# A change to a kernel

A Trainium2 kernel in raw Bass. Each change is traced through the code before it is run; then its result is given, and at the end why.

## The inputs

From the reference program:

~~~python
D_MODEL = 1024
BATCH = 1
SEQ = 2048
DEPTH = 1
CTX_LEN = 256
GRID_W = 64
D_MIX = D_MODEL
HEAD_DIM = 64
D_POOL = D_MIX // 4
D_RWKV = (D_MIX - D_POOL) // 2
D_HGRN = D_MIX - D_POOL - D_RWKV
POOL_WINDOWS = (2, 4, 8, 16)
N_POOL_GROUPS = len(POOL_WINDOWS)
POOL_GROUP = D_POOL // N_POOL_GROUPS
H_RWKV = D_RWKV // HEAD_DIM
H_HGRN = D_HGRN // HEAD_DIM
LORA_W = 64
LORA_A = 64
N_DIR = 2
HGRN_CHUNK = 32
D_RWKV_IN = 3 * D_RWKV + N_DIR * (LORA_W + LORA_A)
D_IN = D_POOL + D_RWKV_IN + 2 * D_HGRN + N_DIR * D_HGRN + D_MIX
ALPHA = float((2 * DEPTH) ** 0.25)
BETA = float((8 * DEPTH) ** -0.25)
LN_EPS = 1e-5
GN_EPS = 64e-5
RMS_EPS = 1e-6
DEPTH_2 = 2
INNER = D_MODEL
A_WIDTH = INNER // 2
B_WIDTH = INNER - A_WIDTH
B_HEADS = B_WIDTH // HEAD_DIM
B_KV_HEADS = B_HEADS // 4
KV_WIDTH = B_KV_HEADS * HEAD_DIM
CONV_WIDTH = 31
Q_BLOCK = 128
ROPE_THETA = 10000.0
C_WIDTH = INNER // 2
C_GROUPS = 4
C_GROUP_DIM = C_WIDTH // C_GROUPS
D_WIDTH = INNER - C_WIDTH
NA_ROWS = 8
def setup_inputs(seed=0):
    out = dict(first_inputs(seed))
    for name, value in second_inputs(seed + 1).items():
        if name != "x":
            out[name + "_2"] = value
    return out
def setup_inputs(seed=0):
    import zlib
    import numpy as np
    out = dict(_drawn_inputs(seed))
    spreads = {}
    factors = {'ctx': 3.826,
     'c_ctx': 3.764,
     'mod_b': 3.835,
     'pool_scale': 4.452,
     'rwkv_w_up': 3.406,
     'rwkv_a0': 8.0,
     'rwkv_gn_g': 7.727,
     'rwkv_gn_b': 8.0,
     'hgrn_norm_g': 7.279,
     'ln_b': 2.872,
     'ctx_2': 4.484,
     'ab_b_ada_2': 8.0,
     'ab_norm_g_2': 8.0,
     'ab_conv_b_2': 8.0,
     'ab_ln_g_2': 8.0,
     'ab_ln_b_2': 8.0,
     'ab_q_norm_g_2': 8.0,
     'ab_k_norm_g_2': 8.0,
     'cd_b_ada_2': 8.0,
     'cd_norm_g_2': 6.981,
     'cd_rpb_2': 8.0}
    for name, (base, spread) in spreads.items():
        noise = np.random.default_rng([zlib.crc32(name.encode()), seed]).standard_normal(out[name].shape)
        drawn = base * np.exp(spread * noise) if base else spread * noise
        out[name] = jnp.asarray(drawn.astype(out[name].dtype))
    for name, factor in factors.items():
        out[name] = (out[name] * factor).astype(out[name].dtype)
    return out
~~~

## The kernel

This version passes the check below. Parts that the changes do not touch are left out, as marked.

~~~python
from contextlib import ExitStack
import numpy as np
import concourse.bass as bass
from concourse import mybir
from concourse.alu_op_type import AluOpType as ALU
F32 = mybir.dt.float32
F32R = mybir.dt.float32r
ACT = mybir.ActivationFunctionType
AX = mybir.AxisListType.X
ds = bass.ds
P = 128
D = 1024
KT = D // P
SEQ = 2048
CTX = 256
T = SEQ + CTX
NT = 512
HD = 64
# ... lines 19 to 26 left out
    def sb(self, name, shape, dt=F32):
        return self.ctx.enter_context(self.nc.sbuf_tensor(f"{self.name}_{name}", list(shape), dt))
    def banks(self, n):
        return [self.ctx.enter_context(self.nc.psum_tensor(f"{self.name}_bank{i}", [P, NT], F32)) for i in range(n)]
    def sem(self, name):
        self.all_sems.append(self.nc.alloc_semaphore(f"{self.name}_{name}"))
        return self.all_sems[-1]
    def sems(self, name, n):
        return [self.sem(f"{name}{i}") for i in range(n)]
class Chain:
    def __init__(self, eng, sem):
        self.eng, self.sem, self.done, self.base, self.n = eng, sem, 0, 0, 0
    def body(self, i, per):
        self.per, self.base, self.n = per, self.done + i * per, 0
    def end(self, count):
        assert self.n == self.per, (self.n, self.per)
        self.done += count * self.per
        self.base, self.n = self.done, 0
    def __call__(self, ins):
        ins.then_inc(self.sem, 1)
        self.n += 1
        self.eng.wait_ge(self.sem, self.base + self.n)
# ... lines 49 to 116 left out
def project_rwkv(nc, s, hT, wv, out, chunks_lat, first_part, row0, shift, w0, w_up, a0, a_up, k_k, k_a, r_k, head_ones, seg, R, E, bonusT, saved):
    W = 2 * P
    NI = MT_R * CH // 2
    ITEMS = [divmod(i, CH // 2) for i in range(NI)]
    TILES = [row0 + 9, row0 + 10] + [row0 + x for m in range(MT_R) for x in (m, 3 + m, 6 + m)]
# ... lines 122 to 124 left out
    LEAD = 6
    CHUNKS = chunks_lat + [(SEQ, CTX)]
    NO = 3
# ... lines 128 to 150 left out
    sg, cum, t2 = ([s.sb(f"{x}{d}", [P, W]) for d in range(2)] for x in ("sg", "cum", "t2"))
# ... lines 152 to 156 left out
    eps_col, sgm = s.sb("eps", [P, 1]), s.sb("sgm", [P, W])
    side = [s.ctx.enter_context(nc.psum_tensor(f"{s.name}_side{x}", [P, NT], F32)) for x in range(3)]
    const_in, eps_set, prm_ready = s.sem("const_in"), s.sem("eps_set"), s.sem("prm_ready")
    raw_in, lora_in, padded, step, fronted = (s.sem(x) for x in ("raw_in", "lora_in", "padded", "step", "fronted"))
    kk_ready, sq_ready, xw_ready, tw_ready, saved_out = (s.sem(x) for x in ("kk_ready", "sq_ready", "xw_ready", "tw_ready", "saved_out"))
    side_full, root, gates, cum_ready, exps = (s.sem(x) for x in ("side_full", "root", "gates", "cum_ready", "exps"))
    arrays_ready, stored, bon_ready, bon_full, bon_sum, bon_out = (
        s.sem(x) for x in ("arrays_ready", "stored", "bon_ready", "bon_full", "bon_sum", "bon_out"))
    def halves(x):
        return x[:].rearrange("p (c t) -> p c t", t=P)
# ... lines 167 to 461 left out
def norm_project(nc, name, x_lat, x_ctx, mod, gain, w, out, groups, ident, eps, later=(), conv=None, rwkv=None):
    NLAT, NCTX = SEQ // P, CTX // P
    TILES = [(x_lat, n, 0, n * P) for n in range(NLAT)] + [(x_ctx, n, 1, SEQ + n * P) for n in range(NCTX)]
    N = len(TILES)
    MC = 384
    PIECES = [(l, c * MC) for l in range(len(later)) for c in range(3 * D // MC)][:12]
    NX = 2 if later else 3
    CHUNKS = [(c * NT, NT) for c in range(SEQ // NT)] + [(SEQ, CTX)]
    with ExitStack() as ctx:
# ... lines 471 to 481 left out
        if later:
# ... lines 483 to 486 left out
            NO = 1
        else:
            weights = weight_tiles()
            w_sb, w_part, w_full, w_high, w_split = weights
            NO = 3
# ... lines 492 to 504 left out
            idn = s1.sb("idn", [P, P])
# ... lines 506 to 518 left out
                w_sb, eo = [hf[0]], [s1.sb("eo", [P, NT])]
# ... lines 520 to 533 left out
            const_in, fac_ready, chain = s1.sem("const_in"), s1.sem("fac_ready"), s1.sem("chain")
# ... lines 535 to 823 left out
        if conv:
            conv_w, conv_b, conv_out = conv
            K, R, HALF = conv_w.shape[0], conv_w.shape[0] // 2, SEQ // 2
# ... lines 827 to 842 left out
        with nc.Block() as block:
# ... lines 844 to 965 left out
            def _(act):
                def store_chunk(k):
                    n, c = divmod(k, 5)
                    t0, cnt = CHUNKS[c]
# ... lines 970 to 1001 left out
def out_project(nc, name, yT, zT, w, parts, kind, gain, bias):
# ... lines 1003 to 1005 left out
    with ExitStack() as ctx:
# ... lines 1007 to 1035 left out
        with nc.Block() as block:
# ... lines 1037 to 1086 left out
            def _(pe):
                def products(u, k):
                    for h in range(2):
                        mm = split_product(nc, ps[2 * u + h][:], [a[:, k, :] for a in m_part[u]],
                                           [a[:, k, h * NT:(h + 1) * NT] for a in w_part], k == 0, k == KT - 1)
                    return mm
# ... lines 1093 to 1118 left out
            def _(dve):
                link = Chain(dve, chain)
# ... lines 1121 to 1172 left out
class Pooling:
    ROWS, W = SEQ // HD, HD
# ... lines 1175 to 1177 left out
        self.nc, self.PT, self.w, self.scale, self.inv_count, self.yT = nc, PT, w, scale, inv_count, yT
# ... lines 1179 to 1183 left out
        self.zeroed, self.const_in, self.u_in = s.sem("zeroed"), s.sem("const_in"), s.sems("u_in", 2)
# ... lines 1185 to 1202 left out
    def vector(self, dve):
        link = Chain(dve, self.chain)
# ... lines 1205 to 1242 left out
D_R = 384
MT_R = D_R // P
CH = T // P
# ... lines 1246 to 1251 left out
def rwkv_scan(nc, R, E, masks, levels, eye, ident, YR):
    C = HD
    NG = MT_R
    NU = 2 * NG
    NCX, NLT = CTX // P, SEQ // P
    NS = NCX + NLT
    LV = 6
# ... lines 1259 to 1261 left out
    CHUNKS = [slice(c * C, (c + 1) * C) for c in range(2)]
    LANES = [(cp, h) for h in range(2) for cp in range(2)]
    PHASES = [(w, b) for b in range(1, LV) for w in "zn"] + [("x", 0), ("p", 0), ("f", 0), ("s", 0)]
    AHEAD = {1: 0, 3: 1, 5: 2, 7: 3, 9: 4, 10: 5}
    PRODS, EVACS = 15, 14
    with ExitStack() as ctx:
# ... lines 1268 to 1271 left out
        W = [[s.sb(f"W{b}{g}", [P, 2, 2, P]) for g in range(NG)] for b in range(2)]
# ... lines 1273 to 1277 left out
        mk = s.sb("mk", [P, 2, 5, C])
        lv = s.sb("lv", [P, 2, LV, P])
        ey = s.sb("ey", [P, P])
        idn = s.sb("idn", [P, P])
# ... lines 1282 to 1286 left out
        const_in, zeroed = s.sem("const_in"), s.sem("zeroed")
# ... lines 1288 to 1303 left out
        with nc.Block() as block:
# ... lines 1305 to 1479 left out
            def _(act):
                act.wait_ge(const_in, 16 * 5)
                def front(k, b, u):
                    act.wait_ge(tl_full, k * (2 * NU) + (b * NU + u + 1))
                    nc.scalar.copy(TK[b][u // 2][:, K_AL:K_V + 1, u % 2, :], tb[:]).then_inc(tl_done, 1)
                def phase(k, b, emit, w, lev, g):
                    made = k * (2 * PRODS) + b * PRODS
                    if w == "z":
                        act.wait_ge(prod[g], made + 2 * lev - 1)
                        n = 2 if lev == 1 else 1
                        nc.scalar.copy(TK[b][g][:, K_Z:K_Z + n, :, :].rearrange("p a u t -> p (a u t)"), db[g][:, 0:n * 2 * P]).then_inc(evac[g], 1)
# ... lines 1491 to 1493 left out
                    elif w == "p":
                        act.wait_ge(prod[g], made + 13)
                        nc.scalar.copy(GY[g][:].rearrange("p c u a k -> p c (u a k)"), gram[:, :, 0:2 * P]).then_inc(gy_done[g], 1)
# ... lines 1497 to 1500 left out
            def _(dve):
# ... lines 1502 to 1504 left out
                def front(k, b, u):
# ... lines 1506 to 1509 left out
                    nc.vector.tensor_tensor(dst, src, mk[:, u % 2, :, :].unsqueeze(1).broadcast_to([P, 2, 5, C]), ALU.mult).then_inc(m4_done, 1)
                def phase(k, b, emit, w, lev, g):
                    made = k * (2 * PRODS) + b * PRODS
                    d = db[g]
                    if w == "n":
                        dve.wait_ge(prod[g], made + 2 * lev)
                        lo = 0 if lev < LV - 1 else 1
                        wt = W[b][g][:, :, lo:, :]
                        nc.vector.tensor_tensor(wt, wt, d[:].rearrange("p (u a t) -> p u a t", u=2, a=2)[:, :, lo:, :], ALU.subtract).then_inc(evac[g], 1)
# ... lines 1519 to 1534 left out
                        if n and emit:
                            dve.wait_ge(y_out[g], k * 64 + (b - 1) * 32)
                            st = nc.vector.tensor_tensor(Y[g][:], d[:, 0:2 * P].rearrange("p (u c t) -> p u c t", u=2, c=2),
                                                         GY[g][:, :, :, 1, :].rearrange("p c u t -> p u c t"), ALU.add)
                        st.then_inc(evac[g], 1)
# ... lines 1540 to 1546 stand in the diff
    HU = HALF // P
    PHASES = [(m, d) for m in range(MT_R) for d in range(2)]
    NP = len(PHASES)
    WALK = [sorted(range(CH), key=lambda c: step_of(d, c)) for d in range(2)]
    NU = NP * CH
    ORDER = ((0, 1), (1, 0))
# ... lines 1553 to 1568 stand in the diff
        S = [s.sb(f"S{u}", [P, HD]) for u in range(6)]
        Y = [s.sb(f"Y{u}", [P, HALF]) for u in range(2)]
        sc = [ctx.enter_context(nc.psum_tensor(f"hg_sc{u}", [P, 2, NT], F32)) for u in range(2)]
# ... lines 1572 to 1581 stand in the diff
        y_kept, y_added, y_out = s.sem("y_kept"), s.sem("y_added"), s.sems("y_out", 2)
        def runs(d):
# ... lines 1584 to 1590 stand in the diff
            return p, n, m, d, WALK[d][n]
        def latents(g):
            p, n = divmod(g, CH)
            return p * NLT + max(0, n - NCX) if g > 0 else 0
        def side(a, j):
            x = (a + j) % 2
            return slice(x * HD, (x + 1) * HD)
        def spot(a, j):
            x = a * PAIRS + j // 2
            return slice(x * HD, (x + 1) * HD)
        with nc.Block() as block:
            @block.sync
# ... lines 1603 to 1613 stand in the diff
                    sp.dma_start(q[m % 2][:], PT[m * P + q0:m * P + q0 + P, 0:SEQ]).then_inc(qv_in[m % 2], 16)
                    sp.dma_start(v[m % 2][:], PT[m * P + i0:m * P + i0 + P, :]).then_inc(qv_in[m % 2], 16)
                load_z(0)
                load_qv(0)
                sp.dma_start(mk[:], masks).then_inc(const_in, 16)
                sp.dma_start(idn[:], ident).then_inc(const_in, 16)
                sp.dma_start(ones[:], head_ones).then_inc(const_in, 16)
                load_z(1)
                for p, (m, d) in enumerate(PHASES):
# ... lines 1623 to 1625 left out
                        load_qv(m + 1)
                    for w, t0 in enumerate(runs(d) if d else ()):
                        sp.wait_ge(y_added, m * NLT + (w + 1) * HU)
                        sp.dma_start(YH[m * P:(m + 1) * P, t0:t0 + HALF], Y[t0 // HALF][:]).then_inc(y_out[t0 // HALF], 16)
                for w in range(2):
# ... lines 1631 to 1663 stand in the diff
                    pool.wait_ge(k_ready, p + 1)
# ... lines 1665 to 1712 stand in the diff
                        act.wait_ge(y_prod, latents(g - NK + 1))
                    act.wait_ge(t_prod, g + 1)
                    nc.scalar.copy(KI[g % NK][:].rearrange("p a t -> p (a t)"), tb[g % 2][:, 0:3 * P]).then_inc(t_evac, 1)
                def keep(g):
                    p, n, m, d, c = unit(g)
                    w = c // HU
                    act.wait_ge(y_prod, latents(g + 1))
                    if c % HU == 0:
# ... lines 1721 to 1802 stand in the diff
                    dve.wait_ge(sc_prod, g + 1)
# ... lines 1804 to 1810 stand in the diff
                        x = nc.vector.scalar_tensor_tensor(new[:], S[(2 * g + i) % 6][:], ec[p % 2][:, at:at + 1], kv, ALU.mult, ALU.add)
                    x.then_inc(states, 1)
                def mask(g):
                    p, n, m, d, c = unit(g)
                    if g >= 2:
                        dve.wait_ge(y_prod, latents(g - 1))
                    pattern = mk[:, d:d + 1, :].broadcast_to([P, 2, MC])
                    nc.vector.tensor_tensor(PR[g % 2][:], sc[g % 2][:, :, 0:MC], pattern, ALU.mult).then_inc(pr_ready, 1)
                def add(g):
                    p, n, m, d, c = unit(g)
                    t = c * P % HALF
                    out = Y[c // HU][:, t:t + P].rearrange("p (a t) -> p a t", a=2)
                    if n == NCX:
                        dve.wait_ge(same_added, 2 * (m + 1))
                    dve.wait_ge(y_prod, latents(g + 1))
                    nc.vector.tensor_tensor(out, yb[:, :, 0:HD], out, ALU.add).then_inc(y_added, 1)
                def times_v(p, i):
                    m = PHASES[p][0]
                    t = slice(i * NT, (i + 1) * NT)
                    dve.wait_ge(same_prod, 4 * m + i + 1)
                    nc.vector.tensor_tensor(k[p % 2][:, t], yb[:, i % 2, :], v[m % 2][:, t], ALU.mult).then_inc(same_evac, 1)
                def add_same(p, w):
                    m = PHASES[p][0]
# ... lines 1834 to 1884 stand in the diff
                        chunk, ra = slice(c * P + a * HD, c * P + (a + 1) * HD), slice(a * HD, (a + 1) * HD)
                        nc.tensor.matmul(tb[g % 2][ra, 0:P], ke[p % 2][:, chunk], idn[:], start=True, stop=True)
                    for a in range(2):
                        chunk = slice(c * P + a * HD, c * P + (a + 1) * HD)
                        for x in range(2):
                            last = nc.tensor.matmul(tb[g % 2][x * HD:(x + 1) * HD, (1 + a) * P:(2 + a) * P], v[m % 2][:, chunk], idn[:], start=True, stop=True)
                    last.then_inc(t_prod, 1)
                def front(g):
# ... lines 1893 to 1896 left out
                        pe.wait_ge(pr_ready, latents(g - 1))
                    for a in range(2):
                        for h in range(2):
                            ra, rh = slice(a * HD, (a + 1) * HD), slice(h * HD, (h + 1) * HD)
                            last = nc.tensor.matmul(sc[g % 2][rh, a, MC:MC + HD], KI[g % NK][ra, 0, rh], KI[g % NK][ra, 1 + a, rh], start=True, stop=True)
# ... lines 1902 to 1908 stand in the diff
                                    rh = slice(h * HD, (h + 1) * HD)
                                    t = (c * P + a * HD) % HALF
                                    tl = slice(t, t + HD)
                                    last = nc.tensor.matmul(sc[g % 2][side(a, j), h, spot(a, j)], LVL[w][rh, j, tl], LVL[w][rh, j, tl], start=True, stop=True)
                    last.then_inc(sc_prod, 1)
# ... lines 1914 to 1920 stand in the diff
                        pe.wait_ge(same_evac, 4 * (m + 1))
                    elif m:
                        pe.wait_ge(y_added, m * NLT)
                    for i, a in enumerate(ORDER[d]):
# ... lines 1925 to 1928 left out
                def back(g):
# ... lines 1930 to 1937 left out
                    last.then_inc(y_prod, 1)
                def same(p, i):
                    m = PHASES[p][0]
                    if i < 2:
                        pe.wait_ge(same_ready, m + 1)
                        pe.wait_ge(y_kept, (m + 1) * NLT)
# ... lines 1944 to 1965 left out
def head_norm(nc, name, items, mean_ones, gather, spread, rope=None, before=None, later=None):
    with ExitStack() as ctx:
        s = Scope(nc, ctx, name)
        WMAX = max(it["w"] for it in items)
        NI, SLOTS, W, NG = len(items), 3, SEQ // 8, 8
# ... lines 1971 to 1973 left out
        for it in items:
            if not any(it["gain"] is x for x in gains):
                gains.append(it["gain"])
        which = [next(j for j, x in enumerate(gains) if x is it["gain"]) for it in items]
# ... lines 1978 to 1989 left out
        MC = 384
# ... lines 1991 to 1998 left out
        const_in, set_up, folded = s.sem("const_in"), s.sem("set_up"), s.sem("folded")
# ... lines 2000 to 2002 left out
        spreaded, scaled, normed, turned, rotated, partial = (s.sem(n) for n in ("spread", "scaled", "normed", "turned", "rotated", "partial"))
# ... lines 2004 to 2006 left out
        def count(n, key):
# ... lines 2008 to 2010 left out
        with nc.Block() as block:
# ... lines 2012 to 2064 left out
            def _(dve):
                def add(n):
                    it, u = items[n], n % SLOTS
                    if it["b"] is not None:
                        dve.wait_ge(a_in[u], 16 * loads(n))
                        nc.vector.tensor_tensor(a[u][:, 0:it["w"]], a[u][:, 0:it["w"]], b[u][:, 0:it["w"]], ALU.add).then_inc(sums, 1)
# ... lines 2071 to 2079 left out
                def scale(n):
# ... lines 2081 to 2200 left out
class Conformer:
    CHUNKS = [(c * NT, NT) for c in range(4)] + [(SEQ, CTX)]
# ... lines 2203 to 2218 left out
        for c, (t0, n) in enumerate(self.CHUNKS):
# ... lines 2220 to 2297 left out
    def gate(self, act, c):
# ... lines 2299 to 2304 left out
        t0 = self.CHUNKS[c][0]
# ... lines 2306 to 2334 left out
def attention(nc, QK, VT, ident, tops, yT, row0):
    NK = T // P
    SC = HD ** -0.5
    BLOCKS = [(kv, pair, c * NT, NT, range(NK)) for kv in range(2) for pair in range(2) for c in range(SEQ // NT)]
# ... lines 2339 to 2342 left out
    TILES = [sum(len(x[4]) for x in BLOCKS[:b]) for b in range(NB + 1)]
    TOPS = []
    for b, (_, _, q0, nq, _) in enumerate(BLOCKS):
# ... lines 2346 to 2366 left out
        for n, part in enumerate(parts if b + 1 < NB else ()):
# ... lines 2368 to 2372 left out
    with ExitStack() as ctx:
        s = Scope(nc, ctx, "at")
        idn, one = s.sb("idn", [P, P]), s.sb("one", [P, HD])
# ... lines 2376 to 2395 left out
        const_in, filled, k_in, v_in = s.sem("const_in"), s.sem("filled"), s.sems("k_in", 2), s.sem("v_in")
# ... lines 2397 to 2409 left out
        with nc.Block() as block:
            @block.sync
            def _(sp):
                def load_q(b):
                    kv, pair, q0, n, _ = BLOCKS[b]
# ... lines 2415 to 2434 left out
                def store(b):
                    kv, pair, q0, n, _ = BLOCKS[b]
# ... lines 2437 to 2460 left out
            def _(pe):
                def scores(t):
# ... lines 2463 to 2465 left out
                    keys = slice(kt * P, (kt + 1) * P)
# ... lines 2467 to 2605 left out
            def _(pool):
# ... lines 2607 to 2614 left out
                def add(t):
                    b = next(b for b in range(NB) if TILES[b] <= t < TILES[b + 1])
                    n, j = width(b), t - TILES[b]
                    pool.wait_ge(exp_done, t + 1)
                    if j == 0:
                        return
                    added[0] = t + 1
                    if j == 1:
                        if b >= 2:
                            pool.wait_ge(z_full, b - 1)
                        if lows[0]:
                            pool.wait_ge(q_low, lows[0])
                        a = nc.gpsimd.tensor_tensor(acc[b % 2][:, 1, 0:n], pr[(t - 1) % 4][:, 1, 0:n], pr[t % 4][:, 1, 0:n], ALU.add)
                        a.then_inc(sum_b, 2)
                    else:
                        pool.wait_ge(sum_b, t)
                        if lows[0]:
                            pool.wait_ge(q_low, lows[0])
                        nc.gpsimd.tensor_tensor(acc[b % 2][:, 1, 0:n], acc[b % 2][:, 1, 0:n], pr[t % 4][:, 1, 0:n], ALU.add).then_inc(sum_b, 1)
                def scale(b):
# ... lines 2635 to 2687 left out
                def add(t):
                    b = next(b for b in range(NB) if TILES[b] <= t < TILES[b + 1])
                    n, j = width(b), t - TILES[b]
                    if j == 0:
                        return
                    dve.wait_ge(exp_done, t + 1)
                    if j == 1:
                        if b >= 2:
                            dve.wait_ge(z_full, b - 1)
                        nc.vector.tensor_tensor(acc[b % 2][:, 0, 0:n], pr[(t - 1) % 4][:, 0, 0:n], pr[t % 4][:, 0, 0:n], ALU.add).then_inc(sum_a, 2)
                    else:
                        dve.wait_ge(sum_a, t)
                        nc.vector.tensor_tensor(acc[b % 2][:, 0, 0:n], acc[b % 2][:, 0, 0:n], pr[t % 4][:, 0, 0:n], ALU.add).then_inc(sum_a, 1)
# ... lines 2701 to 2738 left out
def fourier(nc, PT, w, dft_c, dft_l, yT):
# ... lines 2740 to 2745 left out
    with ExitStack() as ctx:
# ... lines 2747 to 2755 left out
        const_in, cw_prod, cw_ready = (s.sem(n) for n in ("const_in", "cw_prod", "cw_ready"))
        fin, dl_in = s.sems("fin", 4), s.sems("dl_in", 2)
        ab_prod, ab_out, chain, folded = (s.sem(n) for n in ("ab_prod", "ab_out", "chain", "folded"))
        y_prod, y_out, stored = s.sem("y_prod"), s.sem("y_out"), s.sem("stored")
        with nc.Block() as block:
            @block.sync
            def _(sp):
                fv = PT[0:G * P, 0:SEQ].rearrange("(g p) t -> p g t", p=P)
                def load_unit(u):
                    gh, j = UNITS[u]
                    for q in range(NQ):
                        t0 = (2 * q + j) * P
# ... lines 2768 to 2833 left out
            def _(dve):
                link = Chain(dve, chain)
# ... lines 2836 to 2881 left out
def neighbours(nc, QKV, rpb, one_hot, ident, yT, row0):
    NH, QT, ROW = 8, SEQ // P, 64
    R, NDC, NDD = 8, 31, 16
# ... lines 2885 to 2887 left out
    def window(j):
        lo = min(max(2 * j - 4, 0), SEQ // ROW - R)
        inner = 2 <= j < QT - 2
        return lo, R + inner, lo - 2 * j + R - 1, inner
    with ExitStack() as ctx:
# ... lines 2893 to 2895 left out
        idn = s.sb("idn", [P, P])
        rp = s.sb("rp", [64, NH, NDD])
        raw = s.sb("raw", [P, 64])
        const_in, filled, rp_ready, prod, taken = (s.sem(n) for n in ("const_in", "filled", "rp_ready", "prod", "taken"))
# ... lines 2900 to 2926 left out
        def slots(j):
            lo, rows, _, _ = window(j)
# ... lines 2929 to 2933 left out
        with nc.Block() as block:
# ... lines 2935 to 2954 left out
            def _(pe):
                def scores(n):
                    p, j = STEPS[n]
                    lo, rows, _, _ = window(j)
# ... lines 2959 to 3039 left out
            def _(dve):
                def add(n):
                    p, j = STEPS[n]
                    lo, rows, d0, inner = window(j)
                    dve.wait_ge(s_full, n + 1)
                    if n >= 2:
                        dve.wait_ge(exp_ready, 2 * n - 2)
                    table = bi[:, 2 * p:2 * p + 2, :, :] if inner else bt[:, 2 * p:2 * p + 2, d0:d0 + R, :]
                    table = table.rearrange("p h d w -> p h (d w)")
                    nc.vector.tensor_tensor(sw[n % 2][:, :, 0:NT], win[:, 0, :, :], table[:, :, 0:NT], ALU.add).then_inc(added, 1)
# ... lines 3050 to 3075 left out
                def scale(n):
# ... lines 3077 to 3121 left out
            def _(act):
# ... lines 3123 to 3137 left out
                def take(n, h):
# ... lines 3139 to 3142 left out
                    nc.scalar.copy(pt[n % 2][:, h, 4:4 + w, :].rearrange("p a b -> p (a b)"), tb[:, 0:w * P]).then_inc(tb_out, 1)
                def keep_values(p, t):
# ... lines 3145 to 3148 left out
                    nc.scalar.copy(v[p % 2][:, g[0]:g[-1] + 1, :].rearrange("p a b -> p (a b)"), ta[:, 0:len(g) * P]).then_inc(v_ready, 1)
# ... lines 3150 to 3176 left out
def program(nc, a, out):
# ... lines 3178 to 3180 left out
    pT1, pT2, pT3 = scratch("pT1", (33 * P, T)), scratch("pT2", (22 * P, T)), scratch("pT3", (24 * P, T))
    y1, y2, y3 = (scratch(f"y{i}", (D, T)) for i in range(3))
    R, E = scratch("rwkv_chunks", (CH, MT_R, 2, P, 5, P)), scratch("rwkv_ends", (P, 6, 2 * CH))
    bonus, YR, YH = scratch("bonus", (D_R, SEQ)), scratch("y_rwkv", (2, D_R, SEQ)), scratch("y_hgrn", (D_R, SEQ))
    x1, x2, c2, qk = scratch("x1", (SEQ, D)), scratch("x2", (SEQ, D)), scratch("c2", (CTX, D)), scratch("qk", (5 * P, T))
    modulation(nc, [(a["c"], a["c_ctx"], a["mod_w"][0], a["mod_b"][0], mods[0])])
    later = [(a["c_2"], a["c_ctx_2"], a["ab_w_ada_2"][0], a["ab_b_ada_2"][0], mods[1]),
             (a["c_2"], a["c_ctx_2"], a["cd_w_ada_2"][0], a["cd_b_ada_2"][0], mods[2])]
    rwkv = (2, *[a[n][0] for n in ("rwkv_shift", "rwkv_w0", "rwkv_w_up", "rwkv_a0", "rwkv_a_up", "rwkv_k_k", "rwkv_k_a", "rwkv_r_k")],
# ... lines 3190 to 3196 stand in the diff
        items.append(dict(w=SEQ, a=YR[0, r, :], b=YR[1, r, :], center=1, eps=64e-5, gain=a["rwkv_gn_g"][0, r],
                          bias=a["rwkv_gn_b"][0, r], plus=bonus[r, :], rotate=0, out=y1[(2 + m) * P:(3 + m) * P, 0:SEQ]))
        items.append(dict(w=SEQ, a=YH[r, :], b=None, center=0, eps=1e-6, gain=a["hgrn_norm_g"][0, r],
                          bias=None, plus=None, rotate=0, out=y1[(5 + m) * P:(6 + m) * P, 0:SEQ]))
    head_norm(nc, "hn", items, a["head_mean"], a["head_gather"], a["head_spread"], None,
# ... lines 3202 to 3215 left out
    gates = mods[1]
# ... lines 3217 to 3304 left out
~~~

## The check

Each version is built for the chip and then run in the instruction-level simulator with its race detector on. The run must end, and the outputs must be finite and agree with the reference within bounds. A version can fail by a data race, a semaphore race, a deadlock, NaN or inf, wrong values, a read of memory that it has not written, or a refusal by the build. The simulator fills memory that was never written with NaN and refuses most reads of bytes that still belong to an earlier tile.

## Change 1, to the kernel above

~~~diff
--- before.py
+++ after.py
@@ -1540,7 +1540,7 @@
                 for u in range(NU):
                     front(0, 0, u)
                 scan(lambda k, b, emit: walk(k, b, emit, phase, front))
-def hgrn(nc, PT, q0, i0, z0, seg, masks, ident, head_ones, YH):
+def hgrn(nc, PT, q0, i0, z0, masks, ident, head_ones, YH):
     LV = 6
     HALF = SEQ // 2
     NLT, NCX = SEQ // P, CTX // P
@@ -1553,16 +1553,18 @@
     LEAD, NK = 3, 5
     PAIRS = LV // 2
     MC = 2 * PAIRS * HD
-    SPAN = T // 2
+    REGIONS = (slice(0, HALF), slice(HALF, SEQ), slice(SEQ, T))
+    BLOCKS = [T >> (j + 1) for j in range(LV - 1)]
+    STARTS = [sum(BLOCKS[:j]) for j in range(LV)]
     with ExitStack() as ctx:
         s = Scope(nc, ctx, "hg")
         q, v = [s.sb(f"q{u}", [P, SEQ]) for u in range(2)], [s.sb(f"v{u}", [P, T]) for u in range(2)]
-        z, cum, cumk = s.sb("z", [P, T]), s.sb("cum", [P, T]), s.sb("cumk", [P, T])
+        f, fb = [s.sb(f"f{u}", [P, T]) for u in range(2)], [s.sb(f"fb{u}", [P, STARTS[-1]]) for u in range(2)]
         k, ke = [s.sb(f"k{u}", [P, T]) for u in range(2)], [s.sb(f"ke{u}", [P, T]) for u in range(2)]
         qe = [s.sb(f"qe{u}", [P, SEQ]) for u in range(2)]
         ec = [s.sb(f"ec{u}", [P, 2 * CH]) for u in range(2)]
         LVL = [s.sb(f"lv{u}", [P, LV, HALF]) for u in range(2)]
-        sgm, mk, idn = s.sb("sgm", [P, T]), s.sb("mk", [P, 2, MC]), s.sb("idn", [P, P])
+        mk, idn = s.sb("mk", [P, 2, MC]), s.sb("idn", [P, P])
         ones = s.sb("ones", [P, P])
         KI = [s.sb(f"KI{u}", [P, 3, P]) for u in range(NK)]
         PR = [s.sb(f"P{u}", [P, 2, MC]) for u in range(2)]
@@ -1572,10 +1574,8 @@
         yb = ctx.enter_context(nc.psum_tensor("hg_yb", [P, 2, NT], F32))
         tb = [ctx.enter_context(nc.psum_tensor(f"hg_tb{u}", [P, NT], F32)) for u in range(2)]
         const_in, z_in, qv_in = s.sem("const_in"), s.sem("z_in"), s.sems("qv_in", 2)
-        achain, ln_ready, lf_ready, lfk_ready, cum_ready, cumk_ready = (
-            s.sem(n) for n in ("achain", "ln_ready", "lf_ready", "lfk_ready", "cum_ready", "cumk_ready"))
-        k_ready, qexp, ke_arg, ke_ready, qe_ready = (s.sem(n) for n in ("k_ready", "qexp", "ke_arg", "ke_ready", "qe_ready"))
-        lv_arg, lv_exp, lv_ready = s.sems("lv_arg", 2), s.sems("lv_exp", 2), s.sems("lv_ready", 2)
+        k_ready, ke_raw, f_ready, block_step = (s.sem(n) for n in ("k_ready", "ke_raw", "f_ready", "block_step"))
+        q_step, k_step, q_level, k_level = s.sems("q_step", 2), s.sems("k_step", 3), s.sems("q_level", 2), s.sems("k_level", 2)
         t_prod, t_evac, sc_prod, states, pr_ready, y_prod = (
             s.sem(n) for n in ("t_prod", "t_evac", "sc_prod", "states", "pr_ready", "y_prod"))
         k_summed, same_ready, same_prod, same_evac, same_added = (s.sem(n) for n in ("k_summed", "same_ready", "same_prod", "same_evac", "same_added"))
@@ -1584,7 +1584,18 @@
             return (0, HALF) if d == 0 else (HALF, 0)
         def halves(ap, b, d):
             x = ap.rearrange("p (n h b) -> p n h b", h=2, b=b)
-            return (x[:, :, 1, :], x[:, :, 0, :], x[:, :, 0, b - 1:b]) if d == 0 else (x[:, :, 0, :], x[:, :, 1, :], x[:, :, 1, 0:1])
+            return (x[:, :, 1, :], x[:, :, 0, :]) if d == 0 else (x[:, :, 0, :], x[:, :, 1, :])
+        def region(d, w):
+            return REGIONS[w] if w == 2 else slice(runs(d)[w], runs(d)[w] + HALF)
+        def products(p, j):
+            if j == 0:
+                return f[p % 2][:]
+            return ec[p % 2][:] if j == LV else fb[p % 2][:, STARTS[j - 1]:STARTS[j]]
+        def factors(p, j, r):
+            x = products(p, j)[:, r.start >> j:r.stop >> j]
+            late, early = halves(x, 1, PHASES[p][1])
+            n = (r.stop - r.start) >> (j + 1)
+            return late.broadcast_to([P, n, 2 ** j]), early.broadcast_to([P, n, 2 ** j])
         def unit(g):
             p, n = divmod(g, CH)
             m, d = PHASES[p]
@@ -1603,11 +1614,12 @@
             def _(sp):
                 def load_z(p):
                     m, d = PHASES[p]
-                    if p:
-                        sp.wait_ge(lfk_ready, p)
-                        sp.wait_ge(cum_ready, 2 * p)
-                    sp.dma_start(z[:], PT[m * P + z0 + d * D_R:m * P + z0 + d * D_R + P, :]).then_inc(z_in, 16)
-                    sp.dma_start(sgm[:], seg[:, d, :]).then_inc(z_in, 16)
+                    if p >= 2:
+                        for w in range(3):
+                            sp.wait_ge(k_step[w], LV * (p - 1))
+                        for w in range(2):
+                            sp.wait_ge(q_step[w], (LV + 1) * (p - 1))
+                    sp.dma_start(f[p % 2][:], PT[m * P + z0 + d * D_R:m * P + z0 + d * D_R + P, :]).then_inc(z_in, 16)
                 def load_qv(m):
                     if m >= 2:
                         sp.wait_ge(y_added, NLT * (m - 1))
@@ -1631,33 +1643,18 @@
                     sp.wait_ge(y_out[w], 16 * MT_R)
             @block.gpsimd
             def _(pool):
-                def level_args(p, u):
-                    d, t0 = PHASES[p][1], runs(PHASES[p][1])[u]
-                    pool.wait_ge(cumk_ready, 2 * p + 2)
-                    if p:
-                        pool.wait_ge(sc_prod, (p - 1) * CH + NCX + HU * (u + 1))
-                    for j in range(LV):
-                        later, _, r = halves(cum[:, t0:t0 + HALF], 2 ** j, d)
-                        _, earlier, _ = halves(cumk[:, t0:t0 + HALF], 2 ** j, d)
-                        lo, eo, _ = halves(LVL[u][:, j, :], 2 ** j, d)
-                        rb = r.broadcast_to([P, HALF >> (j + 1), 2 ** j])
-                        nc.gpsimd.tensor_tensor(lo, later, rb, ALU.subtract)
-                        nc.gpsimd.tensor_tensor(eo, rb, earlier, ALU.subtract).then_inc(lv_arg[u], 1)
-                def ke_args(p):
-                    d = PHASES[p][1]
-                    at = HD - 1 if d == 0 else 0
-                    pool.wait_ge(cumk_ready, 2 * p + 2)
-                    cv, ckv = (x[:].rearrange("p (c t) -> p c t", t=HD) for x in (cum, cumk))
-                    nc.gpsimd.tensor_tensor(ke[p % 2][:].rearrange("p (c t) -> p c t", t=HD), cv[:, :, at:at + 1].broadcast_to([P, 2 * CH, HD]),
-                                            ckv, ALU.subtract).then_inc(ke_arg, 1)
-                def less_z(p):
-                    pool.wait_ge(lf_ready, p + 1)
-                    nc.gpsimd.tensor_tensor(k[p % 2][:], ke[p % 2][:], z[:], ALU.subtract).then_inc(lfk_ready, 1)
-                def times_q(p):
-                    m = PHASES[p][0]
-                    pool.wait_ge(qv_in[m % 2], (m // 2 + 1) * 32)
-                    pool.wait_ge(qexp, p + 1)
-                    nc.gpsimd.tensor_tensor(qe[p % 2][:], qe[p % 2][:], q[m % 2][:], ALU.mult).then_inc(qe_ready, 1)
+                def key_step(p, w, j):
+                    r = region(PHASES[p][1], w)
+                    if j == 0:
+                        pool.wait_ge(ke_raw, p + 1)
+                        pool.wait_ge(f_ready, p + 1)
+                    else:
+                        pool.wait_ge(k_step[w], LV * p + j)
+                        pool.wait_ge(block_step, LV * p + j)
+                    if w < 2:
+                        pool.wait_ge(k_level[w], LV * p + j + 1)
+                    _, early = halves(ke[p % 2][:, r], 2 ** j, PHASES[p][1])
+                    nc.gpsimd.tensor_tensor(early, early, factors(p, j, r)[0], ALU.mult).then_inc(k_step[w], 1)
                 def same(p):
                     m = PHASES[p][0]
                     x = k[p % 2][:, 0:SEQ]
@@ -1665,48 +1662,52 @@
                     nc.gpsimd.tensor_tensor(x, x, k[1 - p % 2][:, 0:SEQ], ALU.add).then_inc(k_summed, 1)
                     pool.wait_ge(k_summed, m + 1)
                     nc.gpsimd.tensor_tensor(x, x, q[m % 2][:], ALU.mult).then_inc(same_ready, 1)
-                less_z(0)
-                ke_args(0)
-                times_q(0)
+                for j in range(LV):
+                    key_step(0, 2, j)
+                for j in range(LV):
+                    key_step(0, 0, j)
                 for p in range(NP):
-                    level_args(p, 1)
+                    for j in range(LV):
+                        key_step(p, 1, j)
                     if p + 1 < NP:
-                        less_z(p + 1)
-                        ke_args(p + 1)
-                        level_args(p + 1, 0)
-                        times_q(p + 1)
+                        for j in range(LV):
+                            key_step(p + 1, 2, j)
                         if PHASES[p + 1][1]:
                             same(p + 1)
+                        for j in range(LV):
+                            key_step(p + 1, 0, j)
             @block.scalar
             def _(act):
-                link = Chain(act, achain)
-                def magnitude(p):
-                    act.wait_ge(z_in, (p + 1) * 32)
+                def raw_keys(p):
+                    act.wait_ge(z_in, (p + 1) * 16)
+                    if p >= 2:
+                        act.wait_ge(t_prod, (p - 1) * CH)
+                    nc.scalar.activation(ke[p % 2][:], f[p % 2][:], ACT.Sigmoid, scale=-1.0).then_inc(ke_raw, 1)
+                def keep_keys(p):
                     if p >= 2 and PHASES[p][1]:
                         act.wait_ge(same_added, 2 * PHASES[p][0])
                     elif p >= 2:
                         act.wait_ge(same_ready, PHASES[p][0])
-                    link(nc.scalar.activation(k[p % 2][:], z[:], ACT.Abs))
-                def soft(p):
-                    link(nc.scalar.activation(k[p % 2][:], k[p % 2][:], ACT.Exp, scale=-1.0))
-                def softplus(p):
-                    nc.scalar.activation(k[p % 2][:], k[p % 2][:], ACT.Ln, bias=1.0).then_inc(ln_ready, 1)
-                def exp_k(p):
-                    act.wait_ge(cumk_ready, 2 * p + 2)
-                    nc.scalar.activation(k[p % 2][:], k[p % 2][:], ACT.Exp).then_inc(k_ready, 1)
-                def exp_cum(p):
-                    act.wait_ge(cum_ready, 2 * p + 2)
-                    if p >= 2:
-                        act.wait_ge(y_prod, (p - 1) * NLT)
-                    nc.scalar.activation(qe[p % 2][:], cum[:, 0:SEQ], ACT.Exp)
-                    at = HD - 1 if PHASES[p][1] == 0 else 0
-                    nc.scalar.activation(ec[p % 2][:], cum[:].rearrange("p (c t) -> p c t", t=HD)[:, :, at], ACT.Exp).then_inc(qexp, 1)
-                def exp_ke(p):
-                    act.wait_ge(ke_arg, p + 1)
-                    nc.scalar.activation(ke[p % 2][:], ke[p % 2][:], ACT.Exp).then_inc(ke_ready, 1)
-                def exp_levels(p, u, j, count=1):
-                    act.wait_ge(lv_arg[u], LV * p + j + count)
-                    nc.scalar.activation(LVL[u][:, j:j + count, :], LVL[u][:, j:j + count, :], ACT.Exp).then_inc(lv_exp[u], count)
+                    nc.scalar.activation(k[p % 2][:, 0:SEQ], f[p % 2][:, 0:SEQ], ACT.Sigmoid, scale=-1.0).then_inc(k_ready, 1)
+                def gates(p):
+                    act.wait_ge(ke_raw, p + 1)
+                    act.wait_ge(k_ready, p + 1)
+                    nc.scalar.activation(f[p % 2][:], f[p % 2][:], ACT.Sigmoid).then_inc(f_ready, 1)
+                def level(p, w, j):
+                    d = PHASES[p][1]
+                    r = region(d, w)
+                    late, early = halves(LVL[w][:, j, :], 2 ** j, d)
+                    asks, _ = halves(qe[p % 2][:, r], 2 ** j, d)
+                    _, keys = halves(ke[p % 2][:, r], 2 ** j, d)
+                    if p and j == 0:
+                        act.wait_ge(sc_prod, (p - 1) * CH + NCX + HU * (w + 1))
+                    if j:
+                        act.wait_ge(k_step[w], LV * p + j)
+                    else:
+                        act.wait_ge(ke_raw, p + 1)
+                    nc.scalar.copy(early, keys).then_inc(k_level[w], 1)
+                    act.wait_ge(q_step[w], (LV + 1) * p + j + 1)
+                    nc.scalar.copy(late, asks).then_inc(q_level[w], 1)
                 def turned(g):
                     if g >= NK:
                         act.wait_ge(sc_prod, g - NK + 1)
@@ -1721,82 +1722,61 @@
                         act.wait_ge(y_out[w], 16 * m)
                     t = c * P % HALF
                     nc.scalar.copy(Y[w][:, t:t + P].rearrange("p (a t) -> p a t", a=2), yb[:, :, 0:HD]).then_inc(y_kept, 1)
-                magnitude(0)
-                soft(0)
-                softplus(0)
-                exp_cum(0)
-                exp_k(0)
-                exp_ke(0)
-                for g in range(LEAD):
+                raw_keys(0)
+                keep_keys(0)
+                gates(0)
+                for j in range(LV):
+                    level(0, 0, j)
+                    if j in (2, 3):
+                        turned(j - 2)
+                for g in range(2, LEAD):
                     turned(g)
-                exp_levels(0, 0, 0, 3)
-                exp_levels(0, 0, 3, 3)
                 for g in range(NU):
                     p, n = divmod(g, CH)
                     if g + LEAD < NU:
                         turned(g + LEAD)
                     if unit(g)[4] < NLT and unit(g)[3] == 0:
                         keep(g)
-                    if n in (3, 4):
-                        exp_levels(p, 1, 2 * (n - 3))
-                        exp_levels(p, 1, 2 * (n - 3) + 1)
-                    if n in (5, 6):
-                        exp_levels(p, 1, n - 1)
+                    if n < LV:
+                        level(p, 1, n)
                     if p + 1 < NP:
-                        if n == 0:
-                            magnitude(p + 1)
                         if n == 1:
-                            soft(p + 1)
-                        if n == 2:
-                            softplus(p + 1)
-                        if n == 8:
-                            exp_cum(p + 1)
-                        if n == 10:
-                            exp_k(p + 1)
-                        if n == 11:
-                            exp_ke(p + 1)
-                        if n >= 12:
-                            exp_levels(p + 1, 0, n - 12)
+                            raw_keys(p + 1)
+                        if n == 3:
+                            keep_keys(p + 1)
+                        if n == 4:
+                            gates(p + 1)
+                        if 9 <= n < 9 + LV:
+                            level(p + 1, 0, n - 9)
             @block.vector
             def _(dve):
-                def log_f(p):
-                    dve.wait_ge(ln_ready, p + 1)
+                def blocks(p, j):
+                    if j == 1:
+                        dve.wait_ge(f_ready, p + 1)
+                        if p >= 2:
+                            for w in range(3):
+                                dve.wait_ge(k_step[w], LV * (p - 1))
+                    else:
+                        dve.wait_ge(block_step, LV * p + j - 1)
+                    late, early = halves(products(p, j - 1), 1, 0)
+                    out = products(p, j).rearrange("p (n h) -> p n h", h=1)
+                    nc.vector.tensor_tensor(out, late, early, ALU.mult).then_inc(block_step, 1)
+                def first_asks(p, w):
+                    m, d = PHASES[p]
+                    r = region(d, w)
+                    dve.wait_ge(f_ready, p + 1)
+                    dve.wait_ge(qv_in[m % 2], (m // 2 + 1) * 32)
                     if p >= 2:
-                        dve.wait_ge(t_prod, (p - 1) * CH)
-                    nc.vector.scalar_tensor_tensor(ke[p % 2][:], z[:], 0.0, k[p % 2][:], ALU.min, ALU.subtract).then_inc(lf_ready, 1)
-                def running_sums(p, part):
-                    d = PHASES[p][1]
-                    lo = part * SPAN
-                    to = slice(lo + SPAN - 1, lo - 1 if lo else None, -1) if d else slice(lo, lo + SPAN)
-                    dve.wait_ge(lf_ready, p + 1)
-                    if p:
-                        for u in range(2):
-                            dve.wait_ge(lv_arg[u], LV * p)
-                        dve.wait_ge(ke_arg, p)
-                        dve.wait_ge(qexp, p)
-                    nc.vector.tensor_tensor_scan(cum[:, to], sgm[:, to], ke[p % 2][:, to], 0.0, ALU.mult, ALU.add).then_inc(cum_ready, 1)
-                def less_k(p, part):
-                    to = slice(part * SPAN, (part + 1) * SPAN)
-                    dve.wait_ge(cum_ready, 2 * p + part + 1)
-                    dve.wait_ge(lfk_ready, p + 1)
-                    nc.vector.tensor_tensor(cumk[:, to], cum[:, to], k[p % 2][:, to], ALU.subtract).then_inc(cumk_ready, 1)
-                def first_level_args():
-                    d, t0 = PHASES[0][1], runs(PHASES[0][1])[0]
-                    dve.wait_ge(cumk_ready, 2)
-                    for j in range(LV):
-                        later, _, r = halves(cum[:, t0:t0 + HALF], 2 ** j, d)
-                        _, earlier, _ = halves(cumk[:, t0:t0 + HALF], 2 ** j, d)
-                        lo, eo, _ = halves(LVL[0][:, j, :], 2 ** j, d)
-                        rb = r.broadcast_to([P, HALF >> (j + 1), 2 ** j])
-                        nc.vector.tensor_tensor(lo, later, rb, ALU.subtract)
-                        nc.vector.tensor_tensor(eo, rb, earlier, ALU.subtract).then_inc(lv_arg[0], 1)
-                def level_q(p, u, j):
-                    m, d = PHASES[p]
-                    t0 = runs(d)[u]
-                    dve.wait_ge(lv_exp[u], LV * p + j + 1)
-                    lo, _, _ = halves(LVL[u][:, j, :], 2 ** j, d)
-                    lq, _, _ = halves(q[m % 2][:, t0:t0 + HALF], 2 ** j, d)
-                    nc.vector.tensor_tensor(lo, lo, lq, ALU.mult).then_inc(lv_ready[u], 1)
+                        dve.wait_ge(y_prod, (p - 1) * NLT)
+                    nc.vector.tensor_tensor(qe[p % 2][:, r], q[m % 2][:, r], f[p % 2][:, r], ALU.mult).then_inc(q_step[w], 1)
+                def ask_step(p, w, j):
+                    r = region(PHASES[p][1], w)
+                    dve.wait_ge(q_step[w], (LV + 1) * p + j + 1)
+                    dve.wait_ge(q_level[w], LV * p + j + 1)
+                    if j:
+                        dve.wait_ge(block_step, LV * p + j)
+                    late, _ = halves(qe[p % 2][:, r], 2 ** j, PHASES[p][1])
+                    nc.vector.tensor_tensor(late, late, factors(p, j, r)[1], ALU.mult).then_inc(q_step[w], 1)
                 def state(g, i):
                     p, n, m, d, c = unit(g)
                     at = 2 * c + ORDER[d][i]
@@ -1804,7 +1784,7 @@
                     kv = sc[g % 2][:, ORDER[d][i], MC:MC + HD]
                     new = S[(2 * g + i + 1) % 6]
                     if n == 0 and i == 0:
-                        dve.wait_ge(qexp, p + 1)
+                        dve.wait_ge(block_step, LV * (p + 1))
                         x = nc.vector.tensor_copy(new[:], kv)
                     else:
                         dve.wait_ge(states, 2 * g + i)
@@ -1834,51 +1814,51 @@
                     dve.wait_ge(same_evac, 4 * m + 2 * w + 2)
                     dve.wait_ge(y_kept, NLT * (m + 1))
                     nc.vector.tensor_tensor(Y[w][:], Y[w][:], k[p % 2][:, w * HALF:(w + 1) * HALF], ALU.add).then_inc(same_added, 1)
-                log_f(0)
-                for part in range(2):
-                    running_sums(0, part)
-                for part in range(2):
-                    less_k(0, part)
-                first_level_args()
+                first_asks(0, 0)
+                for j in range(1, LV + 1):
+                    blocks(0, j)
+                first_asks(0, 1)
+                for j in range(LV):
+                    ask_step(0, 0, j)
                 dve.wait_ge(const_in, 48)
                 state(0, 0)
                 state(0, 1)
-                for j in range(LV):
-                    level_q(0, 0, j)
                 for g in range(NU):
                     p, n = divmod(g, CH)
-                    if n in (4, 5, 8):
-                        for j in range(2):
-                            level_q(p, 1, 2 * (4, 5, 8).index(n) + j)
-                    if p and n == 0:
-                        level_q(p, 0, LV - 1)
-                    if p + 1 < NP:
-                        if n == 3:
-                            log_f(p + 1)
-                        if n in (6, 7):
-                            running_sums(p + 1, n - 6)
-                        if n in (8, 9):
-                            less_k(p + 1, n - 8)
-                        if n >= 13:
-                            level_q(p + 1, 0, n - 13)
                     if g + 1 < NU:
                         state(g + 1, 0)
                         if unit(g + 1)[4] < NLT:
                             mask(g + 1)
                         state(g + 1, 1)
+                    if unit(g)[4] < NLT and unit(g)[3]:
+                        add(g)
                     if unit(g)[3] and n < NCX:
                         times_v(p, 2 * n)
                         times_v(p, 2 * n + 1)
                         add_same(p, n)
-                    if unit(g)[4] < NLT and unit(g)[3]:
-                        add(g)
+                    if n < LV:
+                        ask_step(p, 1, n)
+                    if p + 1 < NP:
+                        if n == 6:
+                            for j in range(1, 3):
+                                blocks(p + 1, j)
+                        if n == 7:
+                            for j in range(3, LV + 1):
+                                blocks(p + 1, j)
+                            first_asks(p + 1, 0)
+                        if n == 8:
+                            first_asks(p + 1, 1)
+                        if 9 <= n < 9 + LV:
+                            ask_step(p + 1, 0, n - 9)
             @block.tensor
             def _(pe):
                 def turn(g):
                     p, n, m, d, c = unit(g)
                     if n == 0:
-                        pe.wait_ge(ke_ready, p + 1)
+                        pe.wait_ge(k_step[2], LV * (p + 1))
                         pe.wait_ge(qv_in[m % 2], (m // 2 + 1) * 32)
+                    if n >= NCX and (n - NCX) % HU == 0:
+                        pe.wait_ge(k_step[(n - NCX) // HU], LV * (p + 1))
                     if g >= 2:
                         pe.wait_ge(t_evac, g - 1)
                     for a in range(2):
@@ -1902,7 +1882,8 @@
                     if c < NLT:
                         w = (n - NCX) // HU
                         if (n - NCX) % HU == 0:
-                            pe.wait_ge(lv_ready[w], LV * (p + 1))
+                            pe.wait_ge(q_level[w], LV * (p + 1))
+                            pe.wait_ge(k_level[w], LV * (p + 1))
                         for j in range(LV):
                             for h in range(2):
                                 for a in range(2):
@@ -1914,7 +1895,8 @@
                 def asked(g):
                     p, n, m, d, c = unit(g)
                     pe.wait_ge(states, 2 * g + 1)
-                    pe.wait_ge(qe_ready, p + 1)
+                    if (n - NCX) % HU == 0:
+                        pe.wait_ge(q_step[(n - NCX) // HU], (LV + 1) * (p + 1))
                     if n > NCX:
                         pe.wait_ge(y_added if d else y_kept, m * NLT + n - NCX)
                     elif d:
@@ -3190,7 +3172,7 @@
             a["head_ones"], a["seg_64"], R, E, bonus, scratch("lora_saved", (2 * P, T)))
     norm_project(nc, "p1", a["x"][0], a["ctx"][0], mods[0], None, a["w_in"][0], pT1, (), a["ident"], 1e-5, later, rwkv=rwkv)
     rwkv_scan(nc, R, E, a["rwkv_masks"], a["rwkv_levels"], a["eye_64"], a["ident"], YR)
-    hgrn(nc, pT1, 13 * P, 16 * P, 19 * P, a["seg_64"], a["hgrn_masks"], a["ident"], a["head_ones"], YH)
+    hgrn(nc, pT1, 13 * P, 16 * P, 19 * P, a["hgrn_masks"], a["ident"], a["head_ones"], YH)
     items = []
     for m in range(MT_R):
         r = slice(m * P, (m + 1) * P)
~~~

### Trace

1. The diff, hunk by hunk.
- `hgrn` and its call lose `seg`.
- `z, cum, cumk, sgm` go; `f` x2 and `fb` x2 come, with `REGIONS`, `BLOCKS` and `STARTS`.
- Semaphores: `k_step[3]`, `q_step[2]`, `k_level[2]`, `q_level[2]`, `block_step`, `ke_raw` and `f_ready` replace the log-domain ones. `z_in` stays a single semaphore.
- `halves` returns two views; `products` and `factors` are new.
- SP: `load_z` fills `f[p % 2]`, waits only for `p >= 2`, and adds 16 to `z_in`.
- Pool: `key_step` on `ke`; `times_q` is gone.
- ACT: `raw_keys`, `keep_keys`, `gates` and `level` on `ke`, `k`, `f`, `LVL`.
- DVE: `blocks`, `first_asks` and `ask_step` on `fb`, `ec`, `qe`; `add` moves before `times_v`.
- PE: `turn`, `front` and `asked` wait on the new semaphores.

2. Space and shapes. T=2304. `BLOCKS` = 1152, 576, 288, 144, 72, so `STARTS` = 0, 1152, 1728, 2016, 2160, 2232. Removed: 4 x 9216 = 36864 bytes per partition. Added: 2 x 9216 + 2 x 8928 = 36288. The total shrinks. `products(p, 6)` is `ec`, 36 columns, and T>>6 = 36. At j=5 the context slice is 64:72, giving n=4 and broadcast [P,4,32]; `halves` of 256 columns with b=32 also gives n=4. Shapes close.

3. Is the arithmetic the same? The old code formed logsigmoid(z) and subtracted z, giving log f and log(1-f). Now `f`=sigmoid(z) and `ke`=sigmoid(-z). Before step j, an ask holds q times the products inside its 2^j block, and `level` copies exactly that. `ask_step` then multiplies late asks by the early block's product, and keys take the late block's product. For d=1 both views swap together; block products are symmetric, so `halves(..., 1, 0)` in `blocks` is right. After j=5 the span is 64=HD. `k` is now filled only in 0:SEQ, and `same`, `times_v` and `add_same` read only that. Values close.

4. `z_in`. Prologue on SP: `load_z(0)`, `load_qv(0)`, three constants, `load_z(1)`. The guard is `if p >= 2:`, so `load_z(1)` issues with no wait. Both do `.then_inc(z_in, 16)`. The first consumer is `raw_keys(0)`: `act.wait_ge(z_in, (p + 1) * 16)`, which is 16. Can the second DMA's increments help meet it? Previously `if p:` held the second load behind `lfk_ready >= 1`, which followed ACT's consumption of `z_in` at 32. Now nothing orders ACT's wait before the second load. The Trainium skill's DMA page says a DMA's increments come from up to 16 engines that finish independently, that completion is not FIFO per issuing engine, and that two DMAs in flight on one semaphore can let a wait pass before the first has landed. The three constant loads between them are on the same queue and are not waited for. So 16 can be a mixture of both loads: the wait does not establish that `f[0]` is full. This suspicion stays open as a fault.

5. Does it recur for p=2? `load_z(2)` waits `k_step[1] >= 6`. That needs `k_level[1] >= 6` from `level(0,1,5)`, which ACT reaches at n=5, after `raw_keys(1)` at n=1 waited for `z_in >= 32`. That load is ordered behind the earlier wait, as later ones are by the same chain. Only the first pair overlaps.

6. Is `f[p % 2]` free on reload? Its readers are the ACT activations, `blocks` j=1, `first_asks`, and step 0 of asks and keys. The load waits for all three `k_step` at 6(p-1) and both `q_step` at 7(p-1). `ask_step` j=1 itself waits on `block_step`, so `blocks` j=1 is covered. Closed.

7. `fb` and `ec` reuse. `blocks(p,1)` waits for all `k_step` of phase p-2; DVE's own ask steps of that phase are covered through `load_z(p)`, `z_in` and `f_ready`. `ec` is read by `state`, whose later instances wait on `states`. Closed.

8. `ke`. `raw_keys(p)` waits `t_prod >= 18(p-1)`, so all turns of phase p-2 are done. ACT's `level` reads a key slice before Pool changes it: Pool waits `k_level[w] >= 6p+j+1`. ACT's next read waits `k_step[w] >= 6p+j`. Closed.

9. `qe` and `LVL`. `first_asks` waits `y_prod >= 16(p-1)`; `ask_step` waits for its previous step and for `q_level`. `q_step` climbs 7 per phase (1+6), matching `(LV + 1) * (p + 1)`. `level` at j=0 waits `sc_prod >= 18(p-1)+2+8(w+1)`, the last `front` to read `LVL[w]`. Closed.

10. The removed `times_q` held Pool's `qv_in` wait, yet `same(1)` reads `q[0]` on Pool. Is q landed? `key_step(0,1,5)` waits `k_level[1] >= 6`; ACT before that waited `q_step[1] >= 5`, and `first_asks(0,1)` waited `qv_in[0] >= 32`. Ordered transitively. `load_qv(2)` follows `y_added >= 16`, behind `same_added` and so behind `same`. Closed.

11. Cycles? In the prologue `turned(0)` needs `turn(0)`, which needs `k_step[2] >= 6`; Pool does region 2 first, and DVE runs all `blocks(0, j)` before its ask steps. `turned(1)` needs only the context region too. `turn(2)` waits for `k_step[0] >= 6`, needing ACT's `level(0,0,5)`, which comes before `turned(2)`. At n, DVE's `ask_step(p,1,n)` waits on ACT's level n, behind `keep(g)`, whose mask and states DVE issued at n-1. `turn` at n=10 needs ACT through n=5, which needs only turns through n=8. Part of PE's loop is left out; the visible waits show no cycle.

12. `k` reuse: `keep_keys(2)` waits `same_ready >= 1` and `keep_keys(3)` waits `same_added >= 2`, both produced before in program order. `gates` waits `ke_raw` and `k_ready` before it overwrites `f`. Closed.

13. Weighing. The one fault is at the very start of `hgrn`: two unordered DMAs raise `z_in`, and a wait for 16 lies between their totals. It holds on any schedule as an ordering defect, though a simulator that kept one queue's increments in order would let it through. Its consequence, reading a half-landed `f[0]`, is the same fault seen as data; the wait itself is the first thing met. The forecast is a semaphore race on `z_in`.

Verdict before the run: it fails with a semaphore race (chance of passing: 21 in 100).

### Result

The version failed with a semaphore race.

~~~text
SemaphoreRace: Activation (I-26184) waits for semaphore $101 hg_z_in >= 16, which can be met by SP (I-25721) (incremented it to 16) and also by SP (I-25727) (incremented it to 32): on hardware the wait may pass after either.
~~~

## Trying a fix

Step 4 found it: Activation's wait on `hg_z_in` >= 16 is `raw_keys(0)`; SP I-25721 is `load_z(0)` and I-25727 is the unguarded `load_z(1)`. The repair must separate their counts. One semaphore per slot of `f` does so and keeps the early second load.

~~~diff
--- before.py
+++ after.py
@@ -1574,5 +1574,5 @@
         yb = ctx.enter_context(nc.psum_tensor("hg_yb", [P, 2, NT], F32))
         tb = [ctx.enter_context(nc.psum_tensor(f"hg_tb{u}", [P, NT], F32)) for u in range(2)]
-        const_in, z_in, qv_in = s.sem("const_in"), s.sem("z_in"), s.sems("qv_in", 2)
+        const_in, z_in, qv_in = s.sem("const_in"), s.sems("z_in", 2), s.sems("qv_in", 2)
         k_ready, ke_raw, f_ready, block_step = (s.sem(n) for n in ("k_ready", "ke_raw", "f_ready", "block_step"))
         q_step, k_step, q_level, k_level = s.sems("q_step", 2), s.sems("k_step", 3), s.sems("q_level", 2), s.sems("k_level", 2)
@@ -1620,5 +1620,5 @@
                         for w in range(2):
                             sp.wait_ge(q_step[w], (LV + 1) * (p - 1))
-                    sp.dma_start(f[p % 2][:], PT[m * P + z0 + d * D_R:m * P + z0 + d * D_R + P, :]).then_inc(z_in, 16)
+                    sp.dma_start(f[p % 2][:], PT[m * P + z0 + d * D_R:m * P + z0 + d * D_R + P, :]).then_inc(z_in[p % 2], 16)
                 def load_qv(m):
                     if m >= 2:
@@ -1680,5 +1680,5 @@
             def _(act):
                 def raw_keys(p):
-                    act.wait_ge(z_in, (p + 1) * 16)
+                    act.wait_ge(z_in[p % 2], (p // 2 + 1) * 16)
                     if p >= 2:
                         act.wait_ge(t_prod, (p - 1) * CH)
~~~

Each slot's first wait is for 16, which only its own load can supply. `load_z(2)` and `load_z(3)` wait for `k_step` of the phase two back, whose key steps follow `ke_raw` and thus `raw_keys`, so later increments come after the earlier wait. One more semaphore is needed, but change 1 removed 17 and added 13. The main risk is a second fault hidden behind this early stop, in the new level handshakes or left-out loop lines. Chance of passing: 74 in 100.

The patched version passed the check.

The run confirms the diagnosis and shows no second fault; it was not run on a chip. The patch cures the fault: each slot's count now comes from its own loads, in phase order. It gives up no overlap and no part of the change; it costs one more semaphore. The forecast's 17 removed and 13 added count `k_ready`, which the change keeps, on both sides: 16 went and 12 came, four fewer either way. Separate counts are not the only repair, although the forecast says that the repair must separate them: letting `raw_keys(0)` wait for 32, or holding `load_z(1)` until `ke_raw` reaches 1, would also meet the rule, but each gives up some overlap. No other printed load of `hgrn` shares a semaphore in this way; lines 1623 to 1625 of SP's loop are left out.

## Why change 1 failed

The rule that decides: an increment that a wait did not count is safe if it is ordered after the wait, or after the increments that were counted. Before the change, `lfk_ready` and `cum_ready` put the second pair of loads after ACT's wait. After it, `load_z(1)` is ordered after neither.

A chip can be harmed: some engines' increments for `f[1]` can stand in for missing ones of `f[0]`, and the Sigmoid reads stale partitions. The loads in between do not exclude it.

The trace in hindsight. The forecast was right, and by the real cause. Step 4 decided it. Recounted, steps 2, 5 and 9 hold: the buffers shrink from 36864 to 36288 bytes, `load_z(2)` comes after the earlier waits, and `q_step` climbs 7 per phase.

Step 13 left open whether a simulator keeping one queue's increments in order would let it through; the message shows that this checker does not. The patched version settles the value, reuse and cycle doubts of steps 3 and 6 to 12 for the simulator only. Step 11 rested partly on left-out PE lines and said so. Two details of the trace are wrong without bearing on the forecast: in step 3, `times_v` writes `k` within `0:SEQ` and does not read it; in step 13, 16 does not lie between the totals but is the total of the first load alone.

To carry over. When a change adds a second buffer and lets its load issue before the first load has been waited for, check that the second load's increments cannot stand in for the first load's: each load has its own semaphore, or the wait asks for the total of all loads in flight, or the second load is ordered after that wait or after the first load's increments.
